# A change to a kernel

A Trainium2 kernel in raw Bass. Each change is traced through the code before it is run; then its result is given, and at the end why.

## The inputs

From the reference program:

~~~python
D_MODEL = 1024
BATCH = 1
SEQ = 256
DEPTH = 2
D_FF = 3 * D_MODEL
FFN_CONV = 3
N_BRANCH = 3
LRU_WIDTH = D_MODEL // 2
LRU_BLOCKS = 8
LRU_BLOCK_DIM = LRU_WIDTH // LRU_BLOCKS
LRU_CONV = 4
LRU_C = 8.0
DIFF_HEADS = 4
DIFF_HEAD_DIM = D_MODEL // 16
DIFF_WIDTH = DIFF_HEADS * 2 * DIFF_HEAD_DIM
ROT_DIM = DIFF_HEAD_DIM // 4
ROPE_THETA = 500000.0
Q_BLOCK = 128
RWKV_HEAD_DIM = 64
RWKV_WIDTH = D_MODEL // 2
RWKV_HEADS = RWKV_WIDTH // RWKV_HEAD_DIM
DECAY_LORA = 64
AAA_LORA = 64
GATE_LORA = 128
MV_LORA = 32
RWKV_COLS = 3 * RWKV_WIDTH + DECAY_LORA + AAA_LORA + GATE_LORA
NORM_EPS = 1e-6
SUBLN_EPS = 1e-5
GN_EPS = 64e-5
O_LX = N_BRANCH * D_MODEL
O_LY = O_LX + LRU_WIDTH
O_Q = O_LY + LRU_WIDTH
O_K = O_Q + DIFF_WIDTH
O_V = O_K + DIFF_WIDTH
O_RW = O_V + DIFF_WIDTH
IN_COLS = O_RW + RWKV_COLS
kernel_name = "hybrid_rglru_diffattn_rwkv7_adaln_block"
~~~

The reference program's inputs, by name, type and shape:

~~~text
x: float32 [1, 256, 1024]
c: float32 [1, 1024]
positions: int32 [1, 256]
w_mod: float32 [2, 1024, 6144]
b_mod: float32 [2, 6144]
norm1_g: float32 [2, 1024]
norm2_g: float32 [2, 1024]
final_g: float32 [1024]
w_in: float32 [2, 1024, 7424]
w_merge_a: float32 [2, 512, 1024]
w_merge_b: float32 [2, 512, 1024]
w_merge_c: float32 [2, 512, 1024]
w_out: float32 [2, 1024, 1024]
lru_conv_w: float32 [2, 4, 512]
lru_conv_b: float32 [2, 512]
lru_wa: float32 [2, 8, 64, 64]
lru_ba: float32 [2, 8, 64]
lru_wx: float32 [2, 8, 64, 64]
lru_bx: float32 [2, 8, 64]
lru_lambda: float32 [2, 512]
diff_lq1: float32 [2, 64]
diff_lk1: float32 [2, 64]
diff_lq2: float32 [2, 64]
diff_lk2: float32 [2, 64]
diff_subln_g: float32 [2, 128]
rwkv_mu: float32 [2, 1792]
rwkv_w0: float32 [2, 512]
rwkv_w2: float32 [2, 64, 512]
rwkv_a0: float32 [2, 512]
rwkv_a2: float32 [2, 64, 512]
rwkv_g2: float32 [2, 128, 512]
rwkv_kk: float32 [2, 512]
rwkv_ka: float32 [2, 512]
rwkv_rk: float32 [2, 8, 64]
rwkv_lnx_g: float32 [2, 512]
rwkv_lnx_b: float32 [2, 512]
rwkv_v0: float32 [1, 512]
rwkv_v1: float32 [1, 1024, 32]
rwkv_v2: float32 [1, 32, 512]
rwkv_vmu: float32 [1, 32]
ffn_up: float32 [2, 1024, 6144]
ffn_conv_w: float32 [2, 3, 6144]
ffn_conv_b: float32 [2, 6144]
ffn_down: float32 [2, 3072, 1024]
~~~

## The kernel

This version passes the check below. Parts that the changes do not touch are left out, as marked.

~~~python
import math
from contextlib import ExitStack
import numpy as np
import concourse.bass as bass
from concourse import mybir
ALU = mybir.AluOpType
ACT = mybir.ActivationFunctionType
F32 = mybir.dt.float32
F32R = mybir.dt.float32r
I32 = mybir.dt.int32
AX_X = mybir.AxisListType.X
P = 128
D = 1024
S = 256
L = 2
KT = D // P
W = 512
WT = W // P
FT = 3 * D // P
CH = 64
NCH = S // CH
RW, LR, AT, GA, OU, UP, DN, PAIRS = 0, 7, 11, 17, 35, 39, 63, 75
GATES, MERGE = 12, GA + 12
MLP = PAIRS - UP
FIRST = 16
SLOTS = 4
PAIR = 2048
_NAMES = [("n1g", 8), ("n2g", 8), ("bmod", 48), ("mu", 14), ("w0", 4), ("a0", 4), ("v0", 4), ("ba", 4), ("bx", 4),
          ("kk", 4), ("ka", 4), ("rk", 4), ("lng", 4), ("lnb", 4), ("vmu", 1), ("sub", 1), ("cw", 16), ("cb", 4),
          ("lam", 4), ("fw", 144), ("fb", 48), ("fg", 8), ("cc", 8)]
COL, NP = {}, 0
for _n, _w in _NAMES:
    COL[_n] = NP
    NP += _w
IDENT, BLOCKS, ROT = range(3)
NEG0 = 3 * P
RESET = NEG0 + 256
FREQ = RESET + 256
NC_ = FREQ + 1
(M_LOW, M_UP, M_UPI, M_L1, M_U1, M_U2, M_U4, M_U8, M_U16, M_U32, M_ID) = range(11)
NCOMP = 11
AT_MASKS, AT_ROT = 2 * P, 12 * P
WL, WG, WA, WX = 0, 512, 1024, 1536
SQ2PI = 2.0 * math.pi
MAGIC = 1.5 * 2.0 ** 23
C1 = 6.28125
C2 = float(np.float32(SQ2PI - C1))
C3 = SQ2PI - C1 - C2
PI_IN = 3.1415925
EM05 = math.exp(-0.5)
def lambda_init(l):
    return 0.8 - 0.6 * math.exp(-0.3 * l)
def token_units():
    out, k, x = [], GA, 0
    for kind, n in (("gate", 0), ("gate", 1), ("gate", 2), ("merge", 0), ("merge", 1), ("gate", 3), ("merge", 2), ("merge", 3),
                    ("gate", 4), ("gate", 5), ("merge", 4), ("merge", 5)):
        out.append((kind, n, k, x))
        k, x = (k + 2, x + 4) if kind == "gate" else (k + 1, x + 2)
    return out
UNITS = token_units()
NCHUNK = 36
CHUNKS = [(u, j) for u, (kind, _, _, _) in enumerate(UNITS) for j in range(4 if kind == "gate" else 2)]
ENDS = {x0 + (3 if kind == "gate" else 1): u for u, (kind, _, _, x0) in enumerate(UNITS)}
def unit_no(kind, n):
    return next(u for u, unit in enumerate(UNITS) if unit[:2] == (kind, n))
def row_of(g):
    l, k = divmod(g, PAIRS)
    if GA <= k < OU:
        kind, n, k0, _ = UNITS[max(u for u, unit in enumerate(UNITS) if unit[2] <= k)]
        return PAIRS * l + (GA + 2 * n + k - k0 if kind == "gate" else MERGE + n)
    return g
def banks_of(g):
    l, k = divmod(g, PAIRS)
    if GA <= k < OU:
        return [b for u, unit in enumerate(UNITS) if unit[2] == k for b in unit_banks(u)]
    if OU <= k < UP:
        return [k - OU]
    return [g % 4]
def unit_banks(u):
    return [2 * (u % 2), 2 * (u % 2) + 1]
def _emptied():
    count, out = [0] * 4, []
    for g in range(L * PAIRS):
        out.append(list(count))
        if not DN <= g % PAIRS < PAIRS - 4:
            for b in banks_of(g):
                count[b] += 1
    return out
EMPTIED = _emptied()
def mod_part(u):
    return (0, 1, 2, 4, 3, 5)[u % 6]
def mod_row(n):
# ... lines 93 to 99 stand in the diff
FILL_ZY = 6
FILL_TURN, FILL_READ, FILL_CHAIN, FILL_OUT = 4, 8, 4, 8
SCORES = [(0, 0, 0, 4), (0, 1, 0, 4), (1, 0, 0, 2), (1, 1, 0, 2), (1, 0, 2, 2), (1, 1, 2, 2)]
SCORE_BANK = [6, 7, 4, 5, 6, 7]
DIRECT = (3, 7)
UP_BLOCKS = [0] * 4 + [1, 0] * 10
DN_BLOCKS = [[2, 2, 2, 2, 2, 1, 1, 1, 1, 0, 0, 0], [1, 1, 1, 1, 1, 1, 1, 1, 0, 0, 0, 0]]
DN_SUMS = [{2: 5, 4: 6}, {8: 11}]
LOGARITHM = "natural_log"
LOG_EXP = "natural_log_exp_and_others"
LEVELS = [M_U2, M_U4, M_U8, M_U16, M_U32]
def solve_steps():
    steps = [("ak", 0, 0, 4), ("ak", 1, 0, 5), ("n", 0, 0, 6), ("n", 1, 0, 7), ("nt", 0, 0, 4), ("nt", 1, 0, 5)]
    other = 6
    for v in range(len(LEVELS)):
        for kind in ("m", "x"):
            for par in (0, 1):
                steps.append((kind, par, v, other + par))
            other = 10 - other
    return steps
STEPS = solve_steps()
NSTEP = len(STEPS)
SOLVED = [int(n) for n in np.cumsum([1 if k in ("ak", "n", "nt") else 2 for k, _, _, _ in STEPS])]
def step_no(kind, par, v):
    return next(i for i, s in enumerate(STEPS) if s[:3] == (kind, par, v))
def trunk_kernel(nc, wmain, wmod, small, v1v2, params, consts, lqk, x_t, positions, y_t):
    ctx = ExitStack()
    with ctx:
        def sb(name, shape, dt=F32):
            return ctx.enter_context(nc.sbuf_tensor(name, shape, dt))
        def sem(name):
            return ctx.enter_context(nc.semaphore(name))
        X = sb("X", [P, KT, S])
        H = sb("H", [P, KT, S])
        at_h = nc.sbuf_base - KT * S * 4
        at_ring = nc.sbuf_base
        ring = sb("ring", [P, SLOTS, PAIR])
        mring = sb("mring", [P, 2, D])
        macc = sb("macc", [P, 2, D])
        C = sb("C", [P, NC_])
        PR = sb("PR", [P, L, NP])
        PH = sb("PH", [P, L, 20])
        at_sw = nc.sbuf_base
        SW = sb("SW", [P, 2048])
        COS = sb("COS", [P, S])
        SIN = sb("SIN", [P, S])
        at_g = nc.sbuf_base
        G = sb("G", [P, FT, S])
        at_r = nc.sbuf_base
        R = sb("R", [P, 24, S])
        at_k = nc.sbuf_base + WT * S * 4
        ZS = sb("ZS", [P, 12, S])
        at_ab = nc.sbuf_base
        AB = sb("AB", [P, WT, S])
        at_kk = nc.sbuf_base
        KK = sb("KK", [P, WT, S])
        GG = sb("GG", [P, WT, S])
        BON = sb("BON", [P, WT, S])
        E = sb("E", [P, WT, S])
        WY = sb("WY", [P, 2, W])
        SKEW = 64
        sb("skew_room", [P, 16])
        at_y = nc.sbuf_base
        YA = sb("YA", [P, WT, S])
        YB = sb("YB", [P, WT, S])
        at_tk = nc.sbuf_base
        TK = sb("TK", [P, 16, S])
        WH = nc.alloc_sbuf_tensor_at("WH", [P, 2, PAIR], F32R, offset=at_k)
        WLO = nc.alloc_sbuf_tensor_at("WLO", [P, 2, PAIR], F32R, offset=at_k + 16 * S * 4 + SKEW)
        HH = nc.alloc_sbuf_tensor_at("HH", [P, KT, S], F32R, offset=at_y)
        HL = nc.alloc_sbuf_tensor_at("HL", [P, KT, S], F32R, offset=at_tk + 8 * S * 4)
        GH = nc.alloc_sbuf_tensor_at("GH", [P, FT, S], F32R, offset=at_g)
        GL = nc.alloc_sbuf_tensor_at("GL", [P, FT, S], F32R, offset=at_r)
        OWR = nc.alloc_sbuf_tensor_at("OWR", [P, 2, PAIR], F32R, offset=at_r)
        OWT = nc.alloc_sbuf_tensor_at("OWT", [P, 2, PAIR], F32R, offset=at_tk)
        OWH = [OWR[:, 0, :], OWR[:, 1, :], OWT[:, 0, :], OWT[:, 1, :]]
        MH, ML = GL[:, 16:24, :], GH[:, 16:24, :]
        RLO = nc.alloc_sbuf_tensor_at("RLO", [P, SLOTS, PAIR], F32R, offset=at_ring)
        WC = sb("WC", [P, 2, D], F32R)
        WCR = nc.alloc_sbuf_tensor_at("WCR", [P, 2, D], F32R, offset=at_r + 16 * S * 4)
# ... lines 180 to 194 left out
        sm = sb("sm", [P, 92])
        CSIL, NLAM, N8, SUBG, ONE1 = 0, 8, 10, 18, 20
        EPS6, EPS5, EPSG = 21, 22, 23
        MIDS, GF, MX, LSUM = 24, 40, 52, 60
# ... lines 199 to 221 left out
        GM = [ge[:, 0], ge[:, 1], ga[:, 0]]
# ... lines 223 to 228 left out
        def mat(i):
            return C[:, i * P:(i + 1) * P]
# ... lines 231 to 234 left out
        def over(ap, n):
            return ap.unsqueeze(1).broadcast_to([ap.shape[0], n, ap.shape[1]])
        def along(ap, n):
            return ap.unsqueeze(2).broadcast_to([ap.shape[0], ap.shape[1], n])
# ... lines 239 to 308 left out
        pt_mm, pt_ev, ao_mm, ao_sq, as_mm, as_rt, yb_ready = (
            sem("weights_turned"), sem("weights_turned_read"), sem("heads_summed"), sem("heads_squared"),
            sem("head_squares_summed"), sem("head_roots"), sem("yb_ready"))
# ... lines 312 to 315 left out
        zy_mm, zy_ev, rb_mm, rb_ev = sem("zy_summed"), sem("zy_ready"), sem("read_products"), sem("read_ready")
        gm_ready = sem("state_factors_ready")
# ... lines 318 to 349 left out
        def _(sp):
# ... lines 351 to 360 left out
            def pair(g):
                if g >= PAIRS and g < PAIRS + SLOTS:
                    sp.wait_ge(lo_ready, 2 * (g - UP - SLOTS + 1))
                elif g >= SLOTS:
# ... lines 365 to 372 left out
                if b >= 2:
                    sp.wait_ge(qk_ready, 4 * l + b - 1)
                for half in (0, 64):
                    for to, of in ((0, 8), (8, 0)):
                        sp.dma_start(R[half + to:half + to + 8, 12 + 2 * (b % 2):14 + 2 * (b % 2), :],
                                     QK[half + of:half + of + 8, 2 * b:2 * b + 2, :]).then_inc(s_rot[b % 2], 16)
            for l in range(L):
                for g in range(PAIRS * l + (3 if l == 0 else 0), PAIRS * l + 4):
                    pair(g)
                if l:
                    sp.wait_ge(lr_mm, 4 * l)
                    sp.wait_ge(chunk_done, NCHUNK * l)
                else:
                    sp.wait_ge(bd_zero, 1)
                if l == 0:
                    sp.dma_start(lora_weights(l, WL, 1024), small[l, :, 0:1024]).then_inc(s_sw, 16)
                for i in range(2):
                    for par in range(2):
                        at = WA + W * i
                        sp.dma_start(SW[64 * par:64 * par + 64, at:at + W].rearrange("p (j m) -> p j m", j=4)
                                     [:, :, 64 * par:64 * par + 64],
                                     small[l, 64 * par:64 * par + 64, 1024 + 256 * i:1280 + 256 * i]
                                     .rearrange("p (j m) -> p j m", j=4)).then_inc(s_sw, 16)
                if l == 0:
                    for half in (0, 1):
                        rows = slice(64 * half, 64 * half + 64)
                        sp.dma_start(CM[rows, 0:NCOMP - 1, :], consts[rows, AT_MASKS:AT_MASKS + (NCOMP - 1) * P]
                                     .rearrange("p (n s) -> p n s", s=P)[:, :, 64 * half:64 * half + 64]).then_inc(s_masks, 16)
                        sp.dma_start(CM[rows, M_ID, :], consts[rows, 64 * half:64 * half + 64]).then_inc(s_masks, 16)
                if l:
                    sp.wait_ge(pair_done, PAIRS * l)
                    sp.dma_start(V1, v1v2[:, 0:256].rearrange("p (k m) -> p k m", k=KT)).then_inc(s_v12, 16)
                    sp.dma_start(lora_weights(l, WL, 1024), small[l, :, 0:1024]).then_inc(s_sw, 16)
                    sp.dma_start(V2[0:32, :], v1v2[0:32, 256:768]).then_inc(s_v12, 16)
                for k in range(4, UP + 4):
                    pair(PAIRS * l + k)
                    if AT + 4 <= k < AT + 8:
                        rotated_rows(l, k - AT - 4)
                with sp.Fori(1, (PAIRS - UP) // 4) as i:
                    for q in range(4):
                        g0 = PAIRS * l + UP + q
                        sp.wait_ge(lo_ready, i * 8 + (2 * (MLP * l + q) - 6))
                        sp.dma_start(ring[:, g0 % SLOTS, :], wmain[i * 4 + g0]).then_inc(s_w[g0 % SLOTS], 16)
            for j in range(4):
                sp.wait_ge(h_pre, 8 * 4 + 2 * j + 2)
                sp.dma_start(y_t[:, 2 * j:2 * j + 2, :], H[:, 2 * j:2 * j + 2, :]).then_inc(s_out, 16)
            sp.wait_ge(s_out, 64)
        @block.gpsimd
        def _(pool):
            pool.memset(SW[:, WA:WA + 2 * W], 0.0).then_inc(bd_zero, 1)
            pool.memset(sm[:, ONE1:ONE1 + 1], 1.0).then_inc(bd_zero, 1)
            pool.memset(sm[:, EPS6:EPS6 + 1], 1e-6).then_inc(bd_zero, 1)
            pool.memset(sm[:, EPS5:EPS5 + 1], 1e-5).then_inc(bd_zero, 1)
            pool.memset(sm[:, EPSG:EPSG + 1], 64e-5).then_inc(bd_zero, 1)
            pool.memset(ones[:, :], 1.0).then_inc(bd_zero, 1)
            def mod_blocks(a, b):
                for n in range(a, b):
                    if n >= FIRST + 2:
                        pool.wait_ge(mod_used, added(n - 2))
                    pool.dma_start(mring[:, n % 2, :], wmod[mod_row(n)]).then_inc(s_m[n % 2], 16)
            def add_squares(n):
                pool.wait_ge(x_sq, 8 * n + 4)
                pool.tensor_tensor(H[:, 0:2, :], H[:, 0:2, :], H[:, 2:4, :], ALU.add).then_inc(sq_add, 1)
                pool.wait_ge(sq_add, 4 * n - 3)
                pool.tensor_tensor(H[:, 0, :], H[:, 0, :], H[:, 1, :], ALU.add).then_inc(sq_add, 1)
                pool.wait_ge(x_sq, 8 * n + 6)
                pool.tensor_tensor(H[:, 4, :], H[:, 4, :], H[:, 5, :], ALU.add).then_inc(sq_add, 1)
                pool.wait_ge(sq_add, 4 * n - 1)
                pool.tensor_tensor(H[:, 0, :], H[:, 0, :], H[:, 4, :], ALU.add).then_inc(sq_add, 1)
            pool.wait_ge(s_w[2], 16)
            for l in range(L):
                m0 = FIRST + 48 * l
                if l == 0:
                    mod_blocks(m0, m0 + 2)
                    pool.wait_ge(mod_used, added(FIRST - 1))
                else:
                    pool.wait_ge(pair_done, PAIRS * l)
                pool.memset(R[:, 12:16, :], 0.0).then_inc(rot_zero, 1)
                m1 = m0 + 16
                mod_blocks(m0 + 2, m1)
# ... lines 453 to 459 stand in the diff
                    g, b = PAIRS * l + UNITS[u][2], unit_banks(u)[t]
                    pool.wait_ge(bank_free[b], EMPTIED[g][b] + 1)
                    acc = gate_cols(0, t, p % 2)
                    pool.tensor_tensor(acc, acc, gate_cols(1, t, p % 2), ALU.add).then_inc(mg_ready, 1)
                for b in range(2):
                    pool.wait_ge(bon_biased, 4 * l + 2 * b + 2)
# ... lines 466 to 476 stand in the diff
        @block.scalar
        def _(act):
            A = nc.scalar.activation
            act.wait_ge(s_pr, 16)
            act.wait_ge(bd_zero, 6)
            A(sm[:, CSIL:CSIL + 8], PR[:, 0, COL["cc"]:COL["cc"] + 8], ACT.Tanh, scale=0.5).then_inc(pre_act, 1)
            def squares(n, a=0, b=KT):
                if a == 0:
                    act.preload_act_table_set(LOG_EXP)
                if n == 0:
                    act.wait_ge(s_x, 16)
                for m in range(a, b):
                    if n and m % 2 == 0:
                        act.wait_ge(x_tile, 4 * (n - 1) + m // 2 + 1)
                    elif n:
                        g = PAIRS * ((n - 1) // 2) + (OU if n % 2 else PAIRS - 4) + m // 2
                        at = banks_of(g)[0]
                        act.wait_ge(bank_free[at], EMPTIED[g][at] + 1)
                    A(H[:, m, :], X[:, m, :], ACT.Square).then_inc(x_sq, 1)
                if b < KT:
                    return
                act.wait_ge(x_ss, n + 1)
                A(RT[:, :], ps[:, 4, 0:S], ACT.Ln, bias=sm[:, EPS6:EPS6 + 1], scale=1.0 / D).then_inc(astep, tick(n_astep))
                act.wait_ge(astep, n_astep[0])
                A(RT[:, :], RT[:, :], ACT.Exp, scale=-0.5).then_inc(x_rt, 1)
            def shifts(n, u):
                for m in range(KT):
                    act.wait_ge(h_pre, 8 * n + m + 1)
                    if m == 0:
                        act.wait_ge(mod_ready, u + 1)
                    if n % 2:
                        if m == 0:
                            act.wait_ge(pair_done, PAIRS * (n // 2) + OU)
                        A(HH[:, m, :], H[:, m, :], ACT.Identity, bias=mod[:, u, m:m + 1]).then_inc(hh_ready, 1)
                    else:
                        if n == 0 and m < KT - 1:
                            act.wait_ge(h_used, m + 1)
                        elif n == 0:
                            act.wait_ge(pair_done, 2)
                        A(H[:, m, :], H[:, m, :], ACT.Identity, bias=mod[:, u, m:m + 1]).then_inc(h_ready, 1)
            def evac(l, k, out, func=ACT.Identity, scale=1.0):
                g = PAIRS * l + k
                act.wait_ge(pair_done, g + 1)
                return A(out, duo(g % 4), func, scale=scale).then_inc(bank_free[g % 4], 1)
            for l in range(L):
                squares(2 * l)
                shifts(2 * l, 1 if l == 0 else 7)
                if l == 0:
                    act.wait_ge(pair_done, 2)
                    act.wait_ge(cw_ready, 1)
                    for k in range(2):
                        for m in range(2):
                            i = A(G[:, 2 * k + m, :], duo(k)[:, m, :], ACT.Identity, bias=sm[:, CSH + 2 * k + m:CSH + 2 * k + m + 1])
                        i.then_inc(bank_free[k], 1)
                def input_high():
                    act.wait_ge(h_ready, 8 * (l + 1))
                    A(HG0[:, :, :], H[:, 0:4, :], ACT.Copy).then_inc(hg_ready, 1)
                    A(HG1[:, :, :], H[:, 4:8, :], ACT.Copy).then_inc(hg_ready, 1)
                def half_pairs_high(a, b):
                    for y in range(a, b):
                        k, m = LR + y // 2, y % 2
                        g, far = PAIRS * l + k, k >= split_from(l) + 2
                        if m == 0:
                            act.wait_ge(s_w[g % 4], 16 * (g // 4 + 1))
                        if far and m == 0:
                            act.wait_ge(p_half, (GA - LR) * l + k - 2 - split_from(l) + 1)
                        elif far:
                            act.wait_ge(pair_done, g - 2 + 1)
                        A(half_high(y), ring[:, g % 4, m * D:m * D + D], ACT.Copy).then_inc(ph_ready, 1)
                def next_high(k):
                    if l:
                        half_pairs_high(2 * (k + 2 - LR), 2 * (k + 3 - LR))
                if l:
                    input_high()
                    half_pairs_high(2 * (1 - LR), 2 * (3 - LR))
                    evac(l, 0, G[:, 0:2, :])
                    act.wait_ge(zv_up, 1)
                    A(RT[0:32, :], ps[0:32, 6, 0:S], ACT.Copy).then_inc(zv_up, 1)
                    evac(l, 1, G[:, 2:4, :])
                    next_high(1)
# ... lines 557 to 642 left out
                A(sm[:, GF:GF + 12], sm[:, GF:GF + 12], ACT.Exp).then_inc(exps, 1)
# ... lines 644 to 707 left out
                A(TTm.rearrange("p g m s -> p (g m) s"), over(small_mask(M_ID), 16), ACT.Copy).then_inc(i_ready, 1)
                A(Tm.rearrange("p g m s -> p (g m) s"), over(small_mask(M_ID), 16), ACT.Copy).then_inc(i_ready, 1)
# ... lines 710 to 720 left out
                act.wait_ge(yb_ready, 2 * (l + 1))
# ... lines 722 to 729 left out
                for c in range(2):
                    act.wait_ge(zy_mm, 6 * l + 2)
                    A(by_chunk(KK, c), ps[:, 4 + c, :].rearrange("p (t j s) -> p t j s", t=2, s=CH), ACT.Copy).then_inc(zy_ev, 1)
                for tt in range(2):
                    act.wait_ge(zy_mm, 6 * l + 4 + 2 * tt)
                    A(WY[:, tt, :], ps[:, 6 + tt, :], ACT.Copy).then_inc(zy_ev, 1)
# ... lines 736 to 776 left out
                def high(i, n, early=False):
                    b = (g0 + n) % 4
                    act.wait_ge(s_w[b], i * 16 + 16 * ((g0 + n) // 4 + 1))
                    for h in range(2):
# ... lines 781 to 783 left out
                        elif h == 0:
# ... lines 785 to 831 left out
        def _(dve):
# ... lines 833 to 845 left out
            def derived():
# ... lines 847 to 854 left out
                V.scalar_tensor_tensor(CEN[:, :], mat(BLOCKS), -1.0 / 64, mat(IDENT), ALU.mult, ALU.add).then_inc(cen_ready, 1)
# ... lines 856 to 893 left out
                V.reduce_sum(sm[:, 24:25], mat(ROT), AX_X).then_inc(step, tick(n_step))
# ... lines 895 to 925 left out
            def mod_beside(n):
                for _ in range(n):
                    mod_block(beside[0])
                    beside[0] += 1
# ... lines 930 to 949 left out
            for l in range(L):
# ... lines 951 to 953 left out
                if l:
                    mod_beside(2)
# ... lines 956 to 1002 left out
                mod_beside(2)
# ... lines 1004 to 1028 left out
                if l:
                    mod_beside(2)
# ... lines 1031 to 1036 left out
                V.tensor_tensor(cum4, cum4, along(mids, CH), ALU.subtract).then_inc(step, tick(n_step))
                after()
                V.tensor_tensor(sm[:, GF:GF + 12].rearrange("p (j c) -> p j c", c=3),
# ... lines 1040 to 1071 left out
                if l == 0:
                    half_pairs_low(4, 6)
                    mod_beside(2)
# ... lines 1075 to 1121 left out
                def gated(p):
                    u, half = unit_no("merge", p), p % 2
                    g = PAIRS * l + UNITS[u][2]
                    v = unit_no("gate", p)
                    gv = PAIRS * l + UNITS[v][2]
                    dve.wait_ge(pair_done, g + 1)
                    for b in unit_banks(v):
                        dve.wait_ge(bank_free[b], EMPTIED[gv][b] + 1)
                    for t, b in enumerate(unit_banks(u)):
                        gate = gate_cols(min(p // 2, 1), t, half)
                        V.scalar_tensor_tensor(gate, gate, 1.0, ps[:, b, :], ALU.add, ALU.mult).then_inc(bank_free[b], 1)
                    if p >= 4:
                        for t, b in enumerate(unit_banks(u)):
                            acc = gate_cols(0, t, half)
                            dve.wait_ge(mg_ready, 4 * l + 2 * half + t + 1)
                            dve.wait_ge(bank_free[b], EMPTIED[g][b] + 1)
                            V.tensor_tensor(acc, acc, gate_cols(1, t, half), ALU.add).then_inc(merged, 1)
                def dve_chunks(a, b):
                    for x in range(a, b):
                        u = ENDS.get(x - 3)
                        if u in (3, 4, 6):
                            gated(UNITS[u][1])
                        weights_low(x)
                for b in range(4):
# ... lines 1146 to 1152 left out
                    V.tensor_tensor(tmp, tmp, over(SIN[:, :], 2), ALU.mult).then_inc(rope_mul, 1)
                    V.tensor_tensor(qk, qk, over(COS[:, :], 2), ALU.mult).then_inc(step, tick(n_step))
# ... lines 1155 to 1159 left out
                    if b == 1 or b == 3:
                        mod_beside(2)
# ... lines 1162 to 1166 left out
                def read_scores(tt):
                    sc = S0 if tt == 0 else S1
                    for n, (t, c, h0, nh) in enumerate(SCORES):
# ... lines 1170 to 1175 left out
                        if tt == 0:
                            V.tensor_tensor(sc[:, c], quad(b), over(C[:, NEG0 + P:NEG0 + 2 * P], 4), ALU.add).then_inc(sc_read, 1)
                        else:
                            V.tensor_tensor(sc[:, c, h0:h0 + 2, :], duo(b), over(C[:, NEG0:NEG0 + 2 * P], 2), ALU.add).then_inc(sc_read, 1)
# ... lines 1180 to 1194 left out
                    for h in range(4):
                        V.tensor_scalar(sc[:, 0, h, :], sc[:, 0, h, :], sm[:, ls + h:ls + h + 1], None, ALU.mult).then_inc(step, tick(n_step))
                    after()
                    for h in range(4):
                        V.scalar_tensor_tensor(sc[:, 0, h, :], sc[:, 1, h, :], sm[:, ls + 4 + h:ls + 5 + h], sc[:, 0, h, :],
                                               ALU.mult, ALU.add).then_inc(p_ready, 1)
                read_scores(0)
                dve_chunks(4, 5)
                for j in range(4):
                    dve.wait_ge(lr_act, 8 * l + j + 1)
                    V.tensor_scalar(LRA[:, j, :], LRA[:, j, :], 1.0, sm[:, N8 + 4 * l + j:N8 + 4 * l + j + 1], ALU.add, ALU.mult).then_inc(la_ready, 1)
                dve.wait_ge(lr_act, 8 * (l + 1))
                dve.wait_ge(xc_ready, 4 * (l + 1))
                V.scalar_tensor_tensor(XC, LRI, 1.0, XC, ALU.add, ALU.mult).then_inc(step, tick(n_step))
                dve.wait_ge(la_act, 2 * (l + 1))
                V.tensor_tensor(LRA, E[:, :, :], E[:, :, :], ALU.mult).then_inc(step, tick(n_step))
                after()
                V.scalar_tensor_tensor(LRA, LRA, 1.0, ZX, ALU.add, ALU.mult).then_inc(lq_ready, 1)
                dve_chunks(5, 6)
                dve.wait_ge(lq_rt, l + 1)
                V.scalar_tensor_tensor(LRI, LRA, 0.5, XC, ALU.mult, ALU.mult).then_inc(step, tick(n_step))
                dve_chunks(6, 7)
                after()
                for j in range(4):
                    V.tensor_tensor_scan(ZX[:, j, :], E[:, j, :], LRI[:, j, :], 0.0, ALU.mult, ALU.add).then_inc(step, tick(n_step))
                after()
                for k in (LR + 2, LR + 3):
                    g = PAIRS * l + k
                    dve.wait_ge(bank_free[g % 4], EMPTIED[g][g % 4] + 1)
                for j in range(4):
                    V.tensor_tensor(YA[:, j, :], YA[:, j, :], ZX[:, j, :], ALU.mult).then_inc(ya_ready, 1)
                dve_chunks(7, 8)
                read_scores(1)
                dve_chunks(10, 11)
                weights(0)
                dve_chunks(11, 12)
                branch_low(0, YAL[:, :, :], YA[:, :, :], YH[:, :, :])
                dve_chunks(12, 13)
                weights(1)
                dve_chunks(13, 14)
                mod_beside(2)
                dve_chunks(14, 16)
                mod_beside(2)
                for n, b in enumerate((7, 4)):
                    dve.wait_ge(as_rt, 2 * l + n + 1)
                    e = E[:, 2 * n:2 * n + 2, :]
                    V.scalar_tensor_tensor(YB[:, 2 * n:2 * n + 2, :], duo(b), sm[:, SUBG + l:SUBG + l + 1], e,
                                           ALU.mult, ALU.mult).then_inc(yb_ready, 1)
                dve_chunks(16, 17)
                mod_vector(6 * l + 2)
                mod_beside(0 if l else 2)
                dve_chunks(17, 18)
                def blocks_of_two(at, src, mask, odd):
                    m = over(every_other(small_mask(mask), odd), 8)
                    return V.tensor_tensor(E[:, at, :].rearrange("p (j n) -> p j n", j=8), every_other(src, odd), m, ALU.mult)
                dve.wait_ge(s_masks, 64)
                base = NSTEP * l
                mm0 = SOLVED[-1] * l
                for n, (kind, par, v, b) in enumerate(STEPS):
                    dve.wait_ge(t_mm, mm0 + SOLVED[n])
                    if kind == "ak":
                        V.tensor_tensor(Mm[:, par], oct(b), over(small_mask(M_UP), 8), ALU.mult).then_inc(t_ev, 1)
                    elif kind == "n":
                        V.tensor_tensor(Nm[:, par], oct(b), over(small_mask(M_LOW), 8), ALU.mult).then_inc(t_ev, 1)
                    elif kind == "nt":
                        blocks_of_two(par, oct(b), M_U1, 1).then_inc(t_ev, 1)
                        if par:
                            for p2 in range(2):
                                dve.wait_ge(t_ev, base + step_no("n", p2, 0) + 1)
                                blocks_of_two(2 + p2, Nm[:, p2], M_L1, 0).then_inc(step, tick(n_step))
                            dve.wait_ge(i_ready, 2 * (l + 1))
                            dve.wait_ge(t_ev, base + n + 1)
                            for p2 in range(2):
                                for at, T_, odd in ((p2, TTm[:, p2], 1), (2 + p2, Tm[:, p2], 0)):
                                    if at >= 2:
                                        dve.wait_ge(step, n_step[0] - 1 + p2)
                                    V.tensor_tensor(every_other(T_, odd), every_other(T_, odd),
                                                    E[:, at, :].rearrange("p (j n) -> p j n", j=8), ALU.add).then_inc(t_init, 1)
                            dve_chunks(18, 19)
                    elif kind == "m":
# ... lines 1275 to 1281 stand in the diff
                        if par == 1 and v < len(LEVELS) - 1:
                            for p2 in range(2):
                                dve.wait_ge(t_ev, base + step_no("x", p2, v) + 1)
                                V.transpose(flat(Tm[:, p2]), flat(TTm[:, p2])).then_inc(t_turned, 1)
# ... lines 1286 to 1296 stand in the diff
                        dve.wait_ge(u_mm, 3 * l + c)
                        V.tensor_tensor(WY[rows, tt, :], ps[rows, 4, :], WY[rows, tt, :], ALU.add).then_inc(u_ready, 1)
                    if c < NCH - 1:
                        dve.wait_ge(s_mm, 3 * l + c + 1)
                        dve.wait_ge(gm_ready, 3 * l + c + 1)
                        if c == 0:
                            V.tensor_tensor(ST, quad(5), GM[c], ALU.mult).then_inc(st_ready, 1)
                        else:
                            dve.wait_ge(st_ready, 3 * l + c)
                            V.tensor_tensor(ST, ST, quad(5), ALU.add).then_inc(step, tick(n_step))
# ... lines 1307 to 1312 stand in the diff
                    dve.wait_ge(o_ev, 2 * (l + 1))
                    V.tensor_tensor(KK[:, 2 * b:2 * b + 2, :], AB[:, 2 * b:2 * b + 2, :], GG[:, 2 * b:2 * b + 2, :], ALU.mult).then_inc(gn_kk, 1)
                dve_chunks(30, 32)
                for b in range(2):
                    dve.wait_ge(gn_inv, 2 * l + b + 1)
                    dve.wait_ge(gn_kk, 4 * l + 2)
                    k_ = KK[:, 2 * b:2 * b + 2, :]
                    V.tensor_tensor(k_, k_, E[:, 2 * b:2 * b + 2, :], ALU.mult).then_inc(gn_kk, 1)
                    dve.wait_ge(gn_kk, 4 * l + 3 + b)
                    V.tensor_tensor(AB[:, 2 * b:2 * b + 2, :], k_, BON[:, 2 * b:2 * b + 2, :], ALU.add).then_inc(yc_ready, 1)
                dve_chunks(32, 33)
                for b in range(2):
                    branch_low(2 + b, YCL[:, 2 * b:2 * b + 2, :], AB[:, 2 * b:2 * b + 2, :], YCH[:, 2 * b:2 * b + 2, :])
                dve_chunks(33, 36)
                def out_low(j, half):
                    def part(ap):
                        return ap.rearrange("p (m f) -> p m f", m=2)[:, :, W * half:W * half + W]
                    dve.wait_ge(oh_ready, 4 * l + j + 1)
                    b = (PAIRS * l + OU + j) % 4
                    V.tensor_tensor(part(RLO[:, b, :]), part(ring[:, b, :]), part(OWH[j].bitcast(F32)), ALU.subtract).then_inc(ol_ready, 1)
                def merged_low(k):
                    dve.wait_ge(mh_ready, 4 * l + k + 1)
                    V.tensor_tensor(ML[:, 2 * k:2 * k + 2, :], duo(4 + k), MH[:, 2 * k:2 * k + 2, :].bitcast(F32),
                                    ALU.subtract).then_inc(ml_ready, 1)
                gated(4)
                mod_vector(6 * l + 3)
                out_low(0, 0)
                out_low(1, 0)
                merged_low(0)
                merged_low(1)
                gated(5)
                out_low(0, 1)
                out_low(1, 1)
                merged_low(2)
                merged_low(3)
                for j in (2, 3):
                    out_low(j, 0)
                    out_low(j, 1)
                mod_beside(2)
                u = 2 if l == 0 else 8
                dve.wait_ge(mod_ready, u + 1)
                V.tensor_scalar(sm[:, FH:FH + 8], mod[:, u, :], 0.5, None, ALU.mult).then_inc(step, tick(n_step))
                after()
                def residual(g, j, scale):
                    for i in range(2):
                        m = 2 * j + i
                        if m < 6 or m == 7:
                            dve.wait_ge(pair_done, g + 1)
                        elif g % PAIRS < UP:
                            dve.wait_ge(out_half, l + 1)
                        else:
                            dve.wait_ge(half_done, MLP * (l + 1))
                        V.scalar_tensor_tensor(X[:, m, :], residual_ps(g, j, i), scale[:, m:m + 1], X[:, m, :],
                                               ALU.mult, ALU.add).then_inc((x_tile, bank_free[banks_of(g)[0]])[i], 1)
                g0 = PAIRS * l + UP
                def low(i, n):
                    b = (g0 + n) % 4
                    for h in range(2):
                        part = slice(h * D, h * D + D)
                        dve.wait_ge(hi_ready, i * 8 + (2 * (MLP * l + n) + h + 1))
                        V.tensor_tensor(WLO[:, n % 2, part], ring[:, b, part], WH[:, n % 2, part].bitcast(F32),
                                        ALU.subtract).then_inc(lo_ready, 1)
                norm_gain(col(l, "n2g", 0, 8), 3 if l == 0 else 9)
                for j in range(4):
                    if j >= 2:
                        low(0, j - 2)
                    residual(PAIRS * l + OU + j, j, sm[:, FH:FH + 8])
                norm(2 * l + 1, Acol, 6 * l + 4)
                u = 4 if l == 0 else 10
                for m in range(KT):
                    dve.wait_ge(hh_ready, KT * l + m + 1)
                    V.scalar_tensor_tensor(HL[:, m, :], H[:, m, :], mod[:, u, m:m + 1], HH[:, m, :].bitcast(F32),
                                           ALU.add, ALU.subtract).then_inc(hl_ready, 1)
                def conv_read(i, q):
                    if q < 0:
                        return i + EMPTIED[g0 + q + 4][(g0 + q) % 4]
                    return i + (EMPTIED[g0 + q][(g0 + q) % 4] + 1)
                def taps(i, q):
                    b = (g0 + q) % 4
                    for d in (1, 2):
# ... lines 1393 to 1416 left out
                if l == 0:
                    for n in range(4, FT):
                        up_tile(n // 4, n % 4)
                        mod_beside(UP_BLOCKS[n])
# ... lines 1421 to 1427 left out
                for n in range(MLP - FT):
# ... lines 1429 to 1432 left out
                    mod_beside(DN_BLOCKS[l][n])
# ... lines 1434 to 1442 left out
        def _(pe):
# ... lines 1444 to 1545 left out
            for l in range(L):
# ... lines 1547 to 1605 left out
                for b in range(2):
                    last = MM(ps[:, 4 + b, :], mat(BLOCKS), E[:, 2 * b:2 * b + 2, :], start=True, stop=True)
# ... lines 1608 to 1615 left out
                for b in range(2):
                    last = MM(ps[:, 6 + b, :], mat(BLOCKS), BON[:, 2 * b:2 * b + 2, :], start=True, stop=True)
# ... lines 1618 to 1634 left out
                for t in range(2):
                    pe.wait_ge(lr_act, 8 * l + 2 * t + 2)
                    for j in range(4):
                        last = nc.tensor.transpose(ps[:, 4 + t, j * P:(j + 1) * P], VR[:, j, t * P:(t + 1) * P], mat(IDENT))
                    last.then_inc(avt_mm, 1)
                def fill(point):
                    fill_some(FILL[point])
# ... lines 1642 to 1708 left out
                for n, (kt, qt) in enumerate(((0, 0), (0, 1), (1, 1))):
                    pe.wait_ge(sc_read, 6 * (l + 1))
                    for h in range(4):
                        pe.wait_ge(p_ready, 8 * l + 4 * qt + h + 1)
                        src = S0[:, 0, h, :] if qt == 0 else S1[:, 0, h, kt * P:(kt + 1) * P]
                        last = nc.tensor.transpose(ps[:, 4 + n, h * P:(h + 1) * P], src, mat(IDENT))
# ... lines 1715 to 1729 left out
                for n in range(8):
                    t = n % 2
                    src = (KK, AB, K_, V_)[n // 2]
                    pe.wait_ge(yb_ready, 2 * (l + 1))
# ... lines 1734 to 1743 left out
                    for j in range(4):
# ... lines 1745 to 1747 left out
                        else:
                            last = nc.tensor.transpose(out, block_, mat(IDENT))
# ... lines 1750 to 1753 left out
                def chunk_products(b0, a, bb, done):
                    for m in range(8):
                        tt, j = divmod(m, 4)
                        for c in range(2):
                            cols = slice(tt * P + 64 * c, tt * P + 64 * c + 64)
                            for par in range(2):
                                last = MM(ps[halves[c], b0 + par, m * 64:(m + 1) * 64], a[halves[par], j, cols], bb[halves[par], j, cols],
# ... lines 1761 to 1783 left out
                for kind, par, v, b in STEPS[6:]:
                    if kind == "m":
                        if v == 0:
                            pe.wait_ge(t_init, 4 * l + 2 * par + 2)
                            pe.wait_ge(w1_ev, 2 * (l + 1))
                        else:
                            pe.wait_ge(t_ev, base + step_no("x", par, v - 1) + 1)
                        block_products(b, Nm[:, par], TTm[:, par], t_mm)
                    else:
                        pe.wait_ge(t_ev, base + step_no("m", par, v) + 1)
                        if v:
                            pe.wait_ge(t_turned, 8 * l + 2 * (v - 1) + par + 1)
                        block_products(b, Tm[:, par], Mm[:, par], t_mm)
                    if par == 1:
                        fill(LEVEL0 + 2 * v + ("m", "x").index(kind))
                pe.wait_ge(t_ev, base + NSTEP)
                for m in range(8):
                    tt, j = divmod(m, 4)
                    for par in range(2):
                        h = 2 * j + par
                        for c in range(2):
                            last = MM(ps[halves[par], 4 + c, m * 64:(m + 1) * 64], AT_[halves[c], tt, h * 64:(h + 1) * 64],
                                      TTm[halves[c], par, m, :], start=True, stop=True)
                            if (m, par) == (7, 1):
# ... lines 1808 to 1816 left out
                pe.wait_ge(zy_ev, 4 * l + 2)
                chunk_products(4, K_, R_, rb_mm)
                pe.wait_ge(zy_ev, 4 * l + 4)
                chunk_products(6, AB, R_, rb_mm)
                def read_part(tt, m, tokm, first, done):
                    for j in range(4):
                        for par in range(2):
                            h = 2 * j + par
                            at = slice((4 * tt + j) * 64, (4 * tt + j + 1) * 64)
                            for c in range(2):
                                last = MM(ps[halves[par], 6 + c, at], tokm[halves[c], tt, h * 64:(h + 1) * 64],
                                          m[halves[c], par, 4 * tt + j, :], start=(first and j == 0), stop=False, skip_group_check=True)
# ... lines 1829 to 1863 left out
                for b in range(2):
# ... lines 1865 to 1867 left out
                    MM(ps[:, 4 + b, :], mat(BLOCKS), E[:, 2 * b:2 * b + 2, :], start=True, stop=True).then_inc(gn_mm, 1)
# ... lines 1869 to 1874 left out
                def turned(half):
# ... lines 1876 to 1878 left out
                    for m in range(4 * half, 4 * half + 4):
                        for t in range(2):
                            last = nc.tensor.transpose(ps[:, 4 + m // 2, (2 * (m % 2) + t) * P:(2 * (m % 2) + t + 1) * P],
                                                       gate_cols(0, t, half)[:, m % 4 * P:m % 4 * P + P], mat(IDENT))
# ... lines 1883 to 1983 left out
def kernel(x, c, positions, w_mod, b_mod, norm1_g, norm2_g, final_g, w_in, w_merge_a, w_merge_b, w_merge_c, w_out,
# ... lines 1985 to 2035 left out
    for p in range(P):
        if p % 64 < 8:
            rot[p + 8, p] = -1
        elif p % 64 < 16:
# ... lines 2040 to 2059 left out
~~~

## The check

Each version is built for the chip and then run in the instruction-level simulator with its race detector on. The run must end, and the outputs must be finite and agree with the reference within bounds. A version can fail by a data race, a semaphore race, a deadlock, NaN or inf, wrong values, a read of memory that it has not written, or a refusal by the build. The simulator fills memory that was never written with NaN and refuses most reads of bytes that still belong to an earlier tile.

## Change 1, to the kernel above

~~~diff
--- before.py
+++ after.py
@@ -93,7 +93,7 @@
     return 48 * (n // 48) + 8 * mod_part(n // 8) + n % 8
 def added(n):
     return n + 1 - sum(d <= n for d in DIRECT)
-FILL = [8, 32, 48, 32, 36, 8, 20, 8] + [8] + [8, 8] * 4 + [6, 0]
+FILL = [8, 32, 48, 32, 36, 8, 20, 8] + [8] + [8, 8] * 4 + [8, 6]
 LEVEL0 = 9
 WARM = 10
 POOL_LOW = range(19, 27)
@@ -453,7 +453,12 @@
                 for i, x in enumerate(POOL_LOW):
                     pool.wait_ge(wh_ready, NCHUNK * l + x + 1)
                     pool.tensor_tensor(chunk_of(RLO, l, x), chunk_of(ring, l, x), chunk_high(x).bitcast(F32), ALU.subtract).then_inc(pool_low, 1)
-                    mod_blocks(m1 + i, m1 + i + 1)
+                    mod_blocks(m1 + i, m1 + min(i, 6) + 1)
+                pool.wait_ge(zy_ev, 4 * (l + 1))
+                pool.wait_ge(yb_ready, 2 * (l + 1))
+                for c in range(3):
+                    gf = sm[:, GF:GF + 12].rearrange("p (j c) -> p j c", c=3)[:, :, c]
+                    pool.tensor_tensor(GM[c], along(gf, P), over(mat(BLOCKS), 4), ALU.mult).then_inc(gm_ready, 1)
                 for n in range(4):
                     p, t = 2 + n // 2, n % 2
                     u = unit_no("merge", p)
@@ -466,11 +471,7 @@
                     pool.wait_ge(lora_act, 10 * (l + 1))
                     pool.tensor_tensor(BON[:, 2 * b:2 * b + 2, :], BON[:, 2 * b:2 * b + 2, :], GG[:, 2 * b:2 * b + 2, :],
                                        ALU.mult).then_inc(bon_gated, 1)
-                pool.wait_ge(zy_ev, 4 * (l + 1))
-                pool.wait_ge(yb_ready, 2 * (l + 1))
-                for c in range(3):
-                    gf = sm[:, GF:GF + 12].rearrange("p (j c) -> p j c", c=3)[:, :, c]
-                    pool.tensor_tensor(GM[c], along(gf, P), over(mat(BLOCKS), 4), ALU.mult).then_inc(gm_ready, 1)
+                mod_blocks(m1 + 7, m1 + 8)
                 add_squares(2 * l + 1)
                 mod_blocks(m1 + 8, 66 if l == 0 else m0 + 32)
                 add_squares(2 * l + 2)
@@ -1275,7 +1276,7 @@
                         V.tensor_tensor(Mm[:, par], oct(b), over(small_mask(LEVELS[v]), 8), ALU.mult).then_inc(t_ev, 1)
                         if par == 1 and v == 0:
                             branch_low(1, YBL[:, :, :], YB[:, :, :], YH[:, :, :])
-                        elif par == 1:
+                        elif par == 1 and v < 4:
                             mod_beside(1)
                     else:
                         V.tensor_tensor(TTm[:, par], TTm[:, par], oct(b), ALU.add).then_inc(t_ev, 1)
@@ -1286,11 +1287,11 @@
                             if v == 3:
                                 gated(2)
                             mod_beside(1)
-                gated(3)
                 for n in range(4):
                     dst = (RKm if n < 2 else RBm)[:, n % 2]
                     dve.wait_ge(rb_mm, 4 * l + n + 1)
                     V.tensor_tensor(dst, oct(4 + n), over(small_mask(M_UPI), 8), ALU.mult).then_inc(rb_ev, 1)
+                gated(3)
                 for c in range(NCH):
                     tt, rows = c // 2, slice(64 * (c % 2), 64 * (c % 2) + 64)
                     if c:
@@ -1307,6 +1308,8 @@
                             after()
                             V.tensor_tensor(ST, ST, GM[c], ALU.mult).then_inc(st_ready, 1)
                         dve_chunks(27 + c, 28 + c)
+                        if c == 1:
+                            mod_beside(1)
                 dve.wait_ge(gg_ready, 4 * (l + 1))
                 dve.wait_ge(bon_gated, 2 * (l + 1))
                 for b in range(2):
~~~

### Trace

1. Hunks in order.
   - `FILL`: the last two entries go from `6, 0` to `8, 6` (points 17 and 18, filling banks 2 and 3).
   - Pool: the block load for i=7 becomes empty. The `GM`/`gm_ready` group moves before the merge adds and `bon_gated`, and `mod_blocks(m1 + 7, m1 + 8)` moves after `bon_gated` (`mring`, `s_m`, `mod_used`).
   - Vector: no `mod_beside(1)` at m-step v=4; `gated(3)` moves behind the four `rb_ev` writes; one `mod_beside(1)` is added at c==1.

2. Does the Vector block count still match? Take l=0, m0=16, m1=32.
   - Printed calls before the solve: 2, 2, 2+2, 2, 2, 2, so 14 blocks, 16..29. For l=1: 2+2+2+4+2+2+0, also 14.
   - Old solve: x0=30, m1=31, x1=32, m2=33, x2=34, m3=35, x3=36, m4=37.
   - New solve ends at 36; 37 follows at c==1.
   - Afterwards `mod_beside(2)` takes 38 and 39, `UP_BLOCKS` takes 10 and `DN_BLOCKS[0]` takes 14: 24+10+14=48. This equals the layer stride, so none is lost.

3. Are blocks loaded in order and on time?
   - Trips i=0..6 load 32..38; i=7 gives the range 39..39, empty. Block 39 comes from the moved call. Then `mod_blocks(m1 + 8, ...)` starts at 40.
   - Block 37 (i=5) waits for 35 used, at m3. Block 38 waits for 36, at x3. Neither needs the chain.
   - Block 39 waits `mod_used` for `added(37)`, now at c==1. Left in the i=7 trip, it would stop Pool before `gm_ready`, which c==1 needs. The moved call stands after all three `gm_ready` increments, so that cycle does not exist.
   - Block 37 is already issued when Vector reaches c==1.

4. Can the earlier `GM` group block Pool in a cycle?
   - It waits `zy_ev` 4(l+1), i.e. 4 for l=0 and 8 for l=1, and `yb_ready` 2(l+1).
   - Printed `zy_ev` comes from scalar copies after `zy_mm`, which follow `pe.wait_ge(t_ev, base + NSTEP)`.
   - The solve's remaining Vector entries need Pool's low chunks 19..23 and blocks up to 36, all issued before the new waits.
   - On Vector, `mg_ready` is first read in `gated(4)`, and `bon_gated` after the chain.
   - Scalar's gate-4 overwrite must follow the first merge adds. Gate 4 ends with chunk 27, whose low half is made at c==0, after `zy_ev`. No cycle follows from printed lines.

5. Does the `GM` write lose protection?
   - `GM` is `ge[:, 0], ge[:, 1], ga[:, 0]`; the aliases are left out. Both explicit waits move with the group. What vanishes is the incidental wait through `gated(3)`, `bon_biased` and `lora_act`.
   - If `ge` lies on `E`, the attention read is covered by `yb_ready` and the solve's initial reads by `t_init`, then tensor, `t_ev`, `zy_mm` and `zy_ev`. For `ga` nothing printed decides.
   - Operands `sm`, `C` and `GM` are the same Pool operands as before. GPSIMD cannot reach PSUM, and no PSUM operand was added.

6. Does moving `gated(3)` starve the tensor engine? Chunk ends in `CHUNKS`: merge 2 is 20..21, merge 3 is 22..23, gate 4 is 24..27, gate 5 is 28..31.
   - One chunk is two 128-row tiles, two token tiles and presumably three products: 12 matmuls. The old `FILL` sum through x3 is 192+8+64=264; merge 2, which `gated(2)` needs, ends at 22*12=264.
   - Through point 18 the sum was 270 and is now 278. Merge 3 ends at 288. Gate 4 then takes banks 0,1, freed by `gated(2)`. Gate 5, in banks 2,3 freed by `gated(3)`, starts at 336.
   - The rb writes read banks 4..7 and need nothing from `gated(3)`; it reads banks 2,3 behind `pair_done`. Moving it later only relaxes its demand, and still precedes the c=0 chain wait.

7. Can the extra eight matmuls run ahead of their weights?
   - Counting `FILL` alone, point 17 ends at 272 inside chunk 22. By the same count point 18 reaches 278, two into chunk 23 (276..287). Its low half is Pool trip i=4, preceded by block 35 (`mod_used` of 33, at m2): available.
   - Its high half is Scalar's; that placement is left out, as is the exact fill order around the chain. If Scalar cast chunk 23 only after its `zy_mm` wait, the tensor engine would stop. Printed lines do not show this.
   - Chunk 27 begins at 324, 46 matmuls beyond point 18 counting `FILL` alone. The number of `FILL_ZY`, `FILL_TURN` and `FILL_READ` uses is left out, so its margin remains open.

8. Is the chain insertion safe? At c==1 `mod_beside` comes after the `st_ready` work and `dve_chunks(28, 29)`. The c=2 trip waits on `u_mm`, `s_mm`, `gm_ready` and `st_ready`, absolute counts that it does not touch. `step` waits use the running `n_step`. The Trainium skill's vector engine page says a same-engine read after write is unsafe without a semaphore. State is still guarded by `dve.wait_ge(st_ready, 3 * l + c)`.

9. Weighing: no printed line yields a certain fault. The remaining possible ones are a hang from the fuller fill and a race on the unseen `ga`. The riskiest new access is the earlier `GM` write, held by its retained `zy_ev` and `yb_ready` waits; the riskiest load is block 39, closed by its place after `gm_ready`. The counts fit a coherent reordering, so a pass is forecast.

Verdict before the run: it passes the check (chance of passing: 80 in 100).

### Result

The version passed the check.

## Why change 1 passed

A near version deadlocked:

~~~text
DeadlockException: Deadlock detected!
simulate(): machine quiescent with 55 timeline(s) still parked — deadlock:
  core 0 I-1071: parked on SemWait { wait: SyncWait { sync_type: semaphore, id: 219, ant_name: Some("chunk_high_used"), wait_mode: sem_ge_imm, wait_value: Some(26), wait_reg: None }, receive_overhead_ns: 8 }
  core 0 I-184: parked on SemWait { wait: SyncWait { sync_type: semaphore, id: 123, ant_name: Some("pair_done"), wait_mode: sem_ge_imm, wait_value: Some(30), wait_reg: None }, receive_overhead_ns: 0 }
[cut]
~~~

From that version to this one:

~~~diff
--- before.py
+++ after.py
@@ -454,5 +454,5 @@
                     pool.wait_ge(wh_ready, NCHUNK * l + x + 1)
                     pool.tensor_tensor(chunk_of(RLO, l, x), chunk_of(ring, l, x), chunk_high(x).bitcast(F32), ALU.subtract).then_inc(pool_low, 1)
-                    mod_blocks(m1 + i, m1 + i + 1)
+                    mod_blocks(m1 + i, m1 + min(i, 6) + 1)
                 pool.wait_ge(zy_ev, 4 * (l + 1))
                 pool.wait_ge(yb_ready, 2 * (l + 1))
@@ -472,4 +472,5 @@
                     pool.tensor_tensor(BON[:, 2 * b:2 * b + 2, :], BON[:, 2 * b:2 * b + 2, :], GG[:, 2 * b:2 * b + 2, :],
                                        ALU.mult).then_inc(bon_gated, 1)
+                mod_blocks(m1 + 7, m1 + 8)
                 add_squares(2 * l + 1)
                 mod_blocks(m1 + 8, 66 if l == 0 else m0 + 32)
~~~

The riskiest point is block 39, which at l=0 (m1=32) is `m1 + 7`. Its load first runs `pool.wait_ge(mod_used, added(n - 2))`, and added(37) is 38-2=36. Vector now takes block 37 only at `if c == 1:`. That point follows the c=0 wait `dve.wait_ge(gm_ready, 3 * l + c + 1)`, and Pool issues the `GM` products after the `POOL_LOW` loop.

`mod_blocks(m1 + i, m1 + min(i, 6) + 1)` makes trip i=7 empty, so Pool reaches `gm_ready` without needing block 37. `mod_blocks(m1 + 7, m1 + 8)` then loads 39 after `bon_gated`. Block 37 itself, at i=5, waits only for block 35, used inside the solve.

The near version keeps the load of 39 in trip 7. Pool waits for block 37 and Vector waits for `gm_ready`, a cycle. Its message names only `chunk_high_used` >= 26 and `pair_done` >= 30 before the cut. Those are likely downstream waits on a stopped Vector; neither `mod_used` nor `gm_ready` is shown. Before the change, block 37 was taken at m-step v=4, ahead of the chain, so trip 7 could finish.

The deciding rule comes from the code: a wait on an in-order engine must not need an event that itself needs a later instruction of that engine.

The trace in hindsight. Step 3 decided it: "Left in the i=7 trip, it would stop Pool before `gm_ready`" is exactly the near version's fault. Recounted: 14 blocks before the solve, 7 in it, one at c==1, two after it, then 10 and 14, making 48. As sums of the `FILL` entries alone, 264, 270 and 278 also hold.



Step 2's count of x-step blocks rests on the printed condition `if par == 1 and v < len(LEVELS) - 1:`, which encloses that `mod_beside(1)`. Step 6 presumed 12 matmuls per chunk. Step 5 left `ga` open, and step 7 left open the cast of chunk 23 and the margin to chunk 27. The pass shows no race or hang from these in the simulator. A chip run is not run.

To carry over. When a buffer's consumer moves behind a wait on another engine, check every later refill on that engine's queue: the refill that waits for this consumer must be issued after the signal the consumer's path needs.
